# A change to a kernel

A Trainium2 kernel in raw Bass. Each change is traced through the code before it is run; then its result is given, and at the end why.

## The inputs

From the reference program:

~~~python
D_MODEL = 1024
BATCH = 1
SEQ = 256
DEPTH = 1
HEAD_DIM = 64
BLOCK_Q = 128
N_SB_HEADS = 4
DIL_PATTERNS = ((128, 1), (512, 4), (2048, 16))
N_DIL_GROUPS = len(DIL_PATTERNS)
N_DIL_HEADS = 4
N_FOX_HEADS = 4
N_DIFF_HEADS = 4
DIFF_QK_DIM = HEAD_DIM // 2
N_BRANCH = 4
BRANCH_WIDTH = 4 * HEAD_DIM
D_FF = 4 * D_MODEL
RMS_EPS = 1e-6
N_ALIBI = N_DIL_GROUPS * N_DIL_HEADS + N_DIFF_HEADS
SB_W = N_SB_HEADS * HEAD_DIM
DIL_W = N_DIL_GROUPS * N_DIL_HEADS * HEAD_DIM
FOX_W = N_FOX_HEADS * HEAD_DIM
DIFF_QK_W = N_DIFF_HEADS * 2 * DIFF_QK_DIM
DIFF_V_W = N_DIFF_HEADS * HEAD_DIM
GATE_W = N_BRANCH * D_MODEL
SPLIT_SIZES = (SB_W,) * 3 + (DIL_W,) * 3 + (FOX_W,) * 3 + (N_FOX_HEADS,) + (DIFF_QK_W, DIFF_QK_W, DIFF_V_W) + (GATE_W,)
D_IN = sum(SPLIT_SIZES)
SPLIT_OFFSETS = tuple(sum(SPLIT_SIZES[:i + 1]) for i in range(len(SPLIT_SIZES) - 1))
D_MIX = D_MODEL
ATTN_WIDTH = D_MIX // 2
CONV_WIDTH = D_MIX - ATTN_WIDTH
N_HEADS = 8
CONV_KERNEL = 31
MOBA_BLOCK = 256
def setup_inputs(seed=0):
    out = dict(first_inputs(seed))
    for name, value in second_inputs(seed + 1).items():
        if name != "x":
            out[name + "_2"] = value
    return out
def setup_inputs(seed=0):
    import zlib
    import numpy as np
    out = dict(_drawn_inputs(seed))
    spreads = {}
    factors = {'lambda_k1': 2.991,
     'lambda_q2': 5.798,
     'lambda_k2': 5.549,
     'norm1_g_2': 5.032,
     'glu_b_2': 5.659,
     'q_norm_g_2': 8.0,
     'k_norm_g_2': 8.0,
     'dw_b_2': 10.284,
     'conv_ln_g_2': 18.052,
     'conv_ln_b_2': 20.333,
     'norm2_g_2': 3.906}
    for name, (base, spread) in spreads.items():
        noise = np.random.default_rng([zlib.crc32(name.encode()), seed]).standard_normal(out[name].shape)
        drawn = base * np.exp(spread * noise) if base else spread * noise
        out[name] = __import__('jax').numpy.asarray(drawn.astype(out[name].dtype))
    for name, factor in factors.items():
        out[name] = (out[name] * factor).astype(out[name].dtype)
    return out
~~~

## The kernel

This version passes the check below. Parts that the changes do not touch are left out, as marked.

~~~python
import concourse.bass as bass
from concourse import mybir
from contextlib import ExitStack
F32 = mybir.dt.float32
F32R = mybir.dt.float32r
ALU = mybir.AluOpType
ACT = mybir.ActivationFunctionType
AX = mybir.AxisListType
D = 1024
S = 256
EPS = 1e-6
DFF1 = 4096
DFF2 = 2816
NRAW = 4
NSPL = 3
# ... lines 16 to 21 left out
CST = {}
def _layout():
# ... lines 24 to 36 left out
    for name, w in (("DD", 1536), ("MB", 384), ("UO", 256), ("LG", 128)):
# ... lines 38 to 53 left out
QP = [(c, col, dst, sc) for c in range(10) for col, kind, dst, sc in PAIRS[c] if kind == "qk"]
# ... lines 55 to 66 left out
TASKS = [("dil", h, q) for h in range(4) for q in range(2)] + [("fox", h, q) for h in range(4) for q in range(2)] \
    + [("diff", h, q) for h in range(4) for q in range(2)]
def blocks_of(n):
    kind, h, q = TASKS[n]
    return (3 if kind == "dil" else 1) * (q + 1)
def timetable1():
    bg = {s: [] for s in range(72)}
    for i, (c, col, dst, sc) in enumerate(QP):
        first = i == 0 or QP[i - 1][0] != c
        s = 4 * c + (4 if first else 6 if c == 6 else 5) if c < 8 else 43 if first else 45
        if dst in VP:
            for m in range(4):
                bg[VP[dst][m]].append(("vt", (i, m)))
            continue
        bg[s].append(("tp", i))
        bg[s + 1].append(("te", i))
    for h, a in enumerate((8, 9, 14, 15)):
        for k, name in ((0, "sz"), (1, "sm"), (2, "ss"), (4, "sc"), (5, "su"), (6, "sp"), (7, "so")):
            bg[a + k].append((name, h))
    starts = [24, 26, 28, 30, 32, 34, 36, 38]
    starts += [39, 40, 42, 43, 45, 46, 48, 49]
# ... lines 88 to 95 stand in the diff
            stages = zip((0, 1, 3, 4, 5, 6), ("z", "x", "t", "pc", "pv", "wr"))
        for k, name in stages:
            bg[a + k].append((name, n))
    bg[32].append(("fl", 0))
    bg[33].append(("fm", 0))
    bg[34].append(("fc", 0))
    bg[35].append(("fq", 0))
    for t in range(2):
        bg[56 + 3 * t].append(("tt", t))
        bg[57 + 3 * t].append(("tu", t))
        bg[68].append(("dn", t))
# ... lines 107 to 113 stand in the diff
def timetable2():
    bg = {s: [] for s in range(20)}
    bg[5] += [("gt", 0)]
    bg[6] += [("gs", 0), ("gt", 1)]
    bg[7] += [("gs", 1)]
    bg[8] += [("ut", 0), ("ug", 0)]
    bg[9] += [("ut", 1), ("ug", 1), ("ph", 0)]
    bg[10] += [("ph", 1)]
    for i, (a, b, c) in enumerate(((11, 13, 14), (12, 14, 15), (15, 17, 18), (16, 18, 19))):
        bg[a] += [("r0", i), ("ra", i)]
        bg[b].append(("r1", i))
        bg[c].append(("r2", i))
    for s, n in ((10, 7), (14, 3), (16, 2), (18, 2)):
        bg[s].append(("cv", n))
    rank = {"r1": 0, "ug": 0, "r0": 1, "ra": 1}
    for s in bg:
        bg[s].sort(key=lambda x: rank.get(x[0], 2))
    return bg
class Gate:
# ... lines 133 to 135 left out
    def wait_ge(self, sem, v):
        if v > self.had.get(sem.num, 0):
            self.e.wait_ge(sem, v)
            self.had[sem.num] = v
# ... lines 140 to 142 left out
def build(nc, ctx, x_d, w_in, w_br, w_out, w_up, w_dn, w_in2, w_out2, w_g2, w_u2, w_gu, w_d2, par_d, par2_d, cst_d, tw_d, out_d):
# ... lines 144 to 146 left out
    N0, N1 = CST["_n0"], CST["_n1"]
# ... lines 148 to 157 left out
    with ExitStack() as r1:
        qkA = sb("qkA", [128, 16, S], c=r1)
    with ExitStack() as r1:
        qk2T = sb("qk2T", [128, 12, S], c=r1)
    with ExitStack() as r2:
        Bhi = sb("Bhi", [128, 8, S], F32R, c=r2)
        Blo = sb("Blo", [128, 8, S], F32R, c=r2)
# ... lines 165 to 172 left out
        nlf = sb("nlf", [128, 2, 128], c=r1)
# ... lines 174 to 183 left out
        ust = sb("ust", [128, 2, 2, 512], c=r3)
# ... lines 185 to 203 left out
    bank = {0: b[0][:], 1: b[1][:], 2: b[2][:], 3: SS[:, 0:512], 4: SS[:, 512:1024],
            5: TT[:, 0:512], 6: TT[:, 512:1024], 7: OO[:]}
    def sem(name):
        return ctx.enter_context(nc.semaphore(name))
    d_raw = [sem(f"d_raw{i}") for i in range(NRAW)]
    d_piece = [sem(f"d_piece{i}") for i in range(4 * NPC)]
    d_x00, d_x01, d_x1, d_par, d_cst, d_cs1, d_par2, d_tw, d_tw3, d_hp, d_out = [
        sem(n) for n in ("d_x00", "d_x01", "d_x1", "d_par", "d_cst", "d_cs1", "d_par2", "d_tw", "d_tw3", "d_hp",
                         "d_out")]
    s_mm, s_xt, s_tp = sem("s_mm"), sem("s_xt"), sem("s_tp")
    s_sz, s_sc, s_spv = sem("s_sb_scores"), sem("s_sb_sums"), sem("s_sb_pv")
    s_z, s_t, s_o, s_fc = sem("s_scores"), sem("s_pturn"), sem("s_pv"), sem("s_fsum")
    s_ut, s_rt, s_cp = sem("s_uturn"), sem("s_rturn"), sem("s_convpe")
    s_az, s_at, s_ap, s_l1, s_l2 = sem("s_a_scores"), sem("s_a_turn"), sem("s_a_pv"), sem("s_ln1"), sem("s_ln2")
    s_hi, s_xh, s_ev, s_sq = sem("s_whi"), sem("s_xhi"), sem("s_evac"), sem("s_squares")
    s_lx, s_tpa, s_sl, s_sx = sem("s_lamexp"), sem("s_pair_act"), sem("s_sb_ln"), sem("s_sb_exp")
    s_e, s_pc, s_fl, s_sig, s_up = sem("s_exp"), sem("s_pcopy"), sem("s_fln"), sem("s_sigmoid"), sem("s_relu2")
    s_gs, s_rq, s_q2, s_ae, s_ac = sem("s_glusig"), sem("s_rsq"), sem("s_qk2"), sem("s_a_exp"), sem("s_a_copy")
    s_tri, s_aw, s_ln, s_sg, s_u2 = sem("s_masks"), sem("s_a_write"), sem("s_lnsilu"), sem("s_silu"), sem("s_gateup")
    s_ph = sem("s_phases")
    s_act = sem("s_act_step")
# ... lines 225 to 232 stand in the diff
        sem(n) for n in ("s_glu", "s_r4", "s_a_max", "s_a_recip", "s_convdve", "s_convfin", "s_lnnorm")]
    s_hv, s_vt, s_r1s = sem("s_hturn"), sem("s_pair_turn"), sem("s_rootscaled")
    s_dve = sem("s_dve_step")
    s_rs, s_pm, s_pg, s_pad, s_qz = [sem(n) for n in ("s_rsqrt", "s_mixadd", "s_gfin", "s_pad", "s_qzero")]
    s_pool = sem("s_pool_step")
    def pcol(name, i=0, n=1):
# ... lines 239 to 243 left out
    def c1(name, a=0, n=None):
        o, w = CST[name]
        return cs1[:, o + a:o + a + (w - a if n is None else n)]
# ... lines 247 to 253 left out
    def add_unit(src, k0, kn, c0, n):
        v = src[k0 * 128:(k0 + kn) * 128, c0:c0 + n].rearrange("(k p) n -> p k n", p=128)
        units.append((v, kn, n))
# ... lines 257 to 262 left out
    for c, (c0, n) in enumerate(CH1):
# ... lines 264 to 293 left out
    for j in range(8):
        plan_up("up", w_up, j, 512)
        if j:
            plan_down("dn", w_dn, j - 1, 4)
    plan_down("dn", w_dn, 7, 4)
    for i, (c0, n) in enumerate(CH2):
# ... lines 300 to 327 left out
    def done(*tag):
        return groups[tag] + 1
    X = {}
    for key in [("A", t, h) for t in range(2) for h in range(2)] + [("B", t, h) for h in range(2) for t in range(2)] \
            + [("M", t, h) for h in range(2) for t in range(2)] + [("N1", t, n) for t, n in ORD] \
            + [("H", j, t) for j in range(8) for t in range(2)] + [("N2", t, n) for t, n in ORD] \
# ... lines 334 to 341 stand in the diff
    SQ = {key: i for i, key in enumerate([("x", t) for t in range(2)] + [("N1", t, n) for t, n in ORD]
                                         + [("N2", t, n) for t, n in ORD]
                                         + [("F", t, n) for t, n in ORD]
                                         + [("N3", t, n) for t, n in ORD])}
    mhalf = stat(16)
    ss1, r1v, r1_ = stat(2), stat(2), stat(2)
    r1q, r1d = stat(2), stat(2)
    lamt, lame, lam, nlam, lscr = stat(2), stat(2), stat(1), stat(1), stat(64)
    ff, lf, cumq, e1 = stat(8), stat(8), stat(8), stat(8)
# ... lines 351 to 365 left out
    cdv = ust[:, 1, 0, :].rearrange("p (k t) -> p k t", k=2)
    co = ust[:, 0, :, :].rearrange("p a b -> p (a b)").rearrange("p (k t) -> p k t", k=4)
# ... lines 368 to 372 left out
    KTILE = {2: 8, 10: 4, 12: 6, 14: 10, 18: 8, 22: 4}
    def qk_parts(dst):
        if dst in KTILE:
            return [(slice(0, 128), qkA[:, KTILE[dst]:KTILE[dst] + 2, :])]
        if dst == 20:
            return [(slice(32 * b, 32 * b + 32), qB4[32 * b:32 * b + 32, :, b, :]) for b in range(4)]
        if dst in (4, 6):
            return [(slice(64 * b, 64 * b + 64), qB4[64 * b:64 * b + 64, :, 2 * b + (dst - 4) // 2, :])
# ... lines 381 to 386 stand in the diff
        side = [q[2] for q in QP if q[2] not in VP and (q[2] // 2) % 2 == (dst // 2) % 2]
        return (s_tpd, s_tpa)[(dst // 2) % 2], side.index(dst) + 1
    TP = {i: n for n, i in enumerate(i for i, q in enumerate(QP) if q[2] not in VP)}
    def read_out(c):
        mine = [i for i, q in enumerate(QP) if q[0] <= c]
        return [(s_tp, max([TP[i] + 1 for i in mine if i in TP])),
# ... lines 393 to 398 left out
    def xplace(key):
# ... lines 400 to 402 left out
        if k == "Y" and n:
            return Bhi, Blo, 2 + 2 * n, a, 2
        if k in ("B", "N1", "Y"):
            return Bhi, Blo, 4 * n, a, 4
        if k == "H":
            return hhi[:, a % 2], hlo[:, a % 2], 0, n, 4
        return hhi[:, a % 2], hlo[:, a % 2], 0, n, HC2[a]
    def turned(key):
        return (s_hv, HV[key[:2]] + 1) if key[:2] in HV else (s_xt, XT[key] + 1)
    def turned_half(key):
        k, j, t = key
        return hT[:, j % 2, 0:4 if k == "H" else HC2[j], 128 * t:128 * t + 128]
    xbank = {}
    for key in X:
        k, a, n = key
        xbank[key] = {"A": (3 if a else 5) + n, "M": 5 + a, "N1": 5 + a, "N2": 5 + a, "N3": 5 + a, "H": 5 + n,
                      "G": 5 + n}.get(k)
# ... lines 420 to 422 left out
    def _(e):
# ... lines 424 to 446 left out
        e.dma_start(cs1[:], cst_d[:, N0:N0 + N1]).then_inc(d_cs1, 16)
        at = unit_of["up", 1, 0, 0]
        for i in range(NRAW, nu):
# ... lines 450 to 454 left out
            if i == unit_of["p2", 3, 0, 0]:
                w.wait_ge(s_mm, done("dn", 7, 1, 1))
# ... lines 457 to 470 left out
    def _(e):
# ... lines 472 to 476 left out
        def turn4(dst, src, n=4):
# ... lines 478 to 480 left out
        def turn_x(key, src, n=4):
            bk = xbank[key]
            clear(bk)
            turn4(bank[bk], src, n).then_inc(s_xt, 1)
            gone[bk] = (s_xg, XG[key] + 1) if key in XG else (s_xl, X[key] + 1)
        count = [0]
        def product(tag, hi, lo, k0, t, bank_of, first, last, kr=None, at=None, cols=None):
# ... lines 488 to 491 left out
            H = whi[:, i % NSPL, 0:kn * n].rearrange("p (k n) -> p k n", k=kn)
            L = wlo[:, i % NSPL, 0:kn * n].rearrange("p (k n) -> p k n", k=kn)
# ... lines 494 to 536 left out
        def sz(h):
# ... lines 538 to 541 left out
            Q, K = qkA[:, 2 * (h % 2) + h // 2, :], qkA[:, 8 + h // 2, :]
            Z = bank[bk]
            e.matmul(Z[:, 0:256], K[:, 0:128], Q[:, 0:256], start=True, stop=True)
            e.matmul(Z[:, 256:384], K[:, 128:256], Q[:, 128:256], start=True, stop=True).then_inc(s_sz, 1)
            gone[bk] = (s_sm, h + 1)
        def sc(h, s):
# ... lines 548 to 551 left out
            R, L = bank[bk], Sb[:, h % 2, 384:768]
            e.matmul(R[:, 0:384], c1("LG"), L, start=True, stop=False)
            e.matmul(R[:, 128:256], c1("UO", 128, 128), L[:, 256:384], start=False, stop=True).then_inc(s_sc, 1)
            gone[bk] = (s_su, h + 1)
        def sp(h):
# ... lines 557 to 562 left out
            o0, o1 = bank[bk][:, 0:64], bank[bk][:, 64:128]
            e.matmul(o0, zm[:, 0:128], v[:, 0, :], start=True, stop=True)
            e.matmul(o1, zm[:, 128:256], v[:, 0, :], start=True, stop=False)
            e.matmul(o1, zm[:, 256:384], v[:, 1, :], start=False, stop=True).then_inc(s_spv, 1)
            gone[bk] = (s_so, h + 1)
        def z(n):
            kind, h, qb = TASKS[n]
            m = 128 * (qb + 1)
            qs = slice(128 * qb, 128 * qb + 128)
            pr, a = h // 2, h % 2
            if kind == "dil":
# ... lines 574 to 577 left out
                if qb:
                    clear(4)
                for g in range(3):
                    q = qkB[:, 4 * pr + 2 * a + g, qs] if g < 2 else qkA[:, 12 + 2 * a + pr, qs]
                    ins = e.matmul(SS[:, m * g:m * g + m], q, qkA[:, (4, 6, 10)[g] + pr, 0:m], start=True, stop=True)
                ins.then_inc(s_z, 1)
                gone[3] = gone[4] = (s_zf, n + 1)
                return
            bk = zbank[n] = 3 + n % 2
# ... lines 587 to 601 stand in the diff
                clear(bk)
                for c in range(2):
                    ins = e.matmul(Z[:, m * c:m * c + m], qkB[:, 4 * pr + 2 * a + c, qs], qkA[:, 4 + pr, 0:m],
                                   start=True, stop=True)
                ins.then_inc(s_z, 1)
            gone[bk] = (s_zf, n + 1)
        def pt(n, s):
            nb = blocks_of(n)
            if TASKS[n][0] == "diff":
                w.wait_ge(s_cb, n - 15)
# ... lines 612 to 622 left out
        def pv(n):
            kind, h, qb = TASKS[n]
            kn = qb + 1
            if kind == "dil":
                w.wait_ge(s_ev, 12)
                vs = [V[:, kb, 256 + 256 * g + 64 * h:320 + 256 * g + 64 * h] for g in range(3) for kb in range(kn)]
            else:
                w.wait_ge(s_ev, 16 if kind == "fox" else 20)
                o = (1024 if kind == "fox" else 1280) + 64 * h
# ... lines 632 to 635 left out
            for j, v in enumerate(vs):
                ins = e.matmul(bank[bk][:, 0:64], PT[:, n % 2, 128 * j:128 * j + 128], v, start=j == 0,
                               stop=j == len(vs) - 1)
            ins.then_inc(s_o, 1)
            gone[bk] = (s_w, n + 1)
        def fc():
            bk = obank["f"] = next_o()
            w.wait_ge(s_fm, 1)
            clear(bk)
# ... lines 645 to 651 stand in the diff
            key = ("B", t, half)
            xbank[key] = next_t()
            if half == 0:
                w.wait_ge(s_so, 4)
                w.wait_ge(s_w, 8)
            else:
                w.wait_ge(s_w, 16)
                w.wait_ge(s_dn, t + 1)
            turn_x(key, ys[:, t, 512 * half:512 * half + 512])
# ... lines 661 to 680 left out
        for c in range(18):
            for q, (ui, t) in enumerate(order1(c)):
# ... lines 683 to 689 left out
                if c == 0 and q == 0:
                    w.wait_ge(d_x1, 16)
                    for h in range(2):
                        turn_x(("A", 1, h), xr[:, 1, 512 * h:512 * h + 512])
                stages1(4 * c + q)
        gone[0], gone[1] = (s_ev, 35), (s_ev, 36)
        for hf in range(2):
            for n in range(4):
                for t in range(2):
# ... lines 699 to 702 left out
                    product(("br", hf, n, t), Bhi, Blo, 4 * (n // 2), t, lambda c0, bk=bk: bank[bk], True, True,
                            range(2 * (n % 2), 2 * (n % 2) + 2))
                    gone[bk] = (s_mix, 2 * hf + t + 1) if n == 3 else (s_gm, g + 1)
                if hf == 1 and n < 2:
                    w.wait_ge(s_mix, n + 1)
                    turn_x(("M", n, 0), ys[:, n, 0:512])
        def turn_res(name, t, n):
            key = (name, t, n)
            base = {"N1": 0, "N2": 4, "N3": 8}[name]
            w.wait_ge(s_res, base + ORD.index((t, n)) + 1)
            turn_x(key, xr[:, t, 512 * n:512 * n + 512])
        for n in range(2):
            for t in range(2):
# ... lines 716 to 719 left out
                if n == 1 and t == 0:
                    for t_ in range(2):
                        w.wait_ge(s_mix, 2 + t_ + 1)
                        turn_x(("M", t_, 1), ys[:, t_, 512:1024])
        for k, (t, n) in enumerate(ORD):
# ... lines 725 to 728 left out
            if k:
                turn_res("N1", *ORD[k - 1])
        def up(name, j, src, hi, lo, tail=None):
            for q, (ui, t) in enumerate(PLAIN):
                bk = 1 + t
                if src:
                    w.wait_ge(s_xl, X[src, t, ui] + 1)
                if ui == 0:
                    clear(bk)
                product((name, j, ui, t), hi, lo, 4 * ui, t, lambda c0, bk=bk: bank[bk], ui == 0, ui == 1)
                if tail:
                    tail(q)
        def down(name, j, key, last, tail=None):
            hi, lo = hhi[:, j % 2], hlo[:, j % 2]
            for k, (n, t) in enumerate(PLAIN):
                bk = W_ACC[t, n]
                w.wait_ge(s_xl, X[key, j, t] + 1)
                if j == 0:
                    clear(bk)
                product((name, j, n, t), hi, lo, 0, t, lambda c0, bk=bk: bank[bk], j == 0, last)
                if last:
                    gone[bk] = (s_res, 4 + k + 1)
# ... lines 751 to 768 stand in the diff
            w.wait_ge(s_ev, 36 + (2 if c == 0 else 0) + i + 1)
            clear(bk)
            turn4(bank[bk], ys[:, i, 512 * c:512 * c + 512]).then_inc(s_ut, 1)
            gone[bk] = (s_gs, i + 1) if c else (s_ug, i + 1)
        def rturn(i):
            w.wait_ge(s_ra, i + 1)
# ... lines 775 to 792 left out
        def az(h):
# ... lines 794 to 796 left out
            Z, q, k = bank[bk], qk2T[:, 4 * (h % 2) + h // 2, :], qk2T[:, 8 + h // 2, :]
            w.wait_ge(s_tri, 1)
            e.matmul(Z[:, 0:128], q[:, 0:128], k[:, 0:128], start=True, stop=False)
            e.matmul(Z[:, 0:128], identR[:], triR[:], start=False, stop=True)
            e.matmul(Z[:, 128:384], q[:, 128:256], k, start=True, stop=False)
            e.matmul(Z[:, 256:384], identR[:], triR[:], start=False, stop=True).then_inc(s_az, 1)
# ... lines 803 to 912 left out
        for t in range(2):
            w.wait_ge(s_xl, X["G", 5, t] + 1)
# ... lines 915 to 918 left out
    def _(e):
        w = Gate(e)
        n_own = [0]
        def own(ins):
            ins.then_inc(s_act, 1)
            n_own[0] += 1
            return n_own[0]
# ... lines 926 to 1021 left out
        def x(n):
            kind, h, qb = TASKS[n]
            i, m = n % 8, 128 * (qb + 1)
            w.wait_ge(s_m, n + 1)
            if kind == "diff":
                for c in range(2):
                    P = Sb[:, n % 2, m * c:m * c + m]
                    ins = e.activation(P, P, ACT.Exp, bias=stat_m[i][:, c:c + 1], accum_out=stat_s[i][:, c:c + 1])
            else:
                P = Sb[:, n % 2, 0:128 * blocks_of(n)]
# ... lines 1032 to 1039 left out
        def fl():
# ... lines 1041 to 1045 left out
            e.activation(e1, e1, ACT.Ln, bias=1.0).then_inc(s_fl, 1)
# ... lines 1047 to 1091 left out
        def norm_turn(name, t, n, o):
            base = {"N1": 0, "N3": 8}[name]
            w.wait_ge(s_res, base + ORD.index((t, n)) + 1)
            if name == "N1":
# ... lines 1096 to 1104 left out
        def out_proj(name, norm, o):
# ... lines 1106 to 1113 left out
            for k, (t, n) in enumerate(ORD):
# ... lines 1115 to 1118 left out
        out_proj("wo", "N1", o2)
        def relu2(j, t):
            o = ust[:, j % 2, t, :]
            w.wait_ge(s_mm, done("up", j, 1, t))
            w.wait_ge(s_rs, RS["r2"] + 1)
            if j >= 2:
                w.wait_ge(*turned(("H", j - 2, t)))
            k = own(e.activation(o, bank[1 + t], ACT.Relu, scale=r2_[:, t:t + 1]))
            w.wait_ge(s_act, k)
            e.activation(o, o, ACT.Square).then_inc(s_up, 1)
        def hidden_hi(j):
            for t in range(2):
                if j >= 2:
                    w.wait_ge(s_mm, done("dn", j - 2, 1, 1))
                if ("H", j) in HV:
                    w.wait_ge(*turned(("H", j, t)))
                    x_hi(("H", j, t), turned_half(("H", j, t)))
                else:
                    x_hi(("H", j, t))
        for j in range(8):
            for q, (ui, t) in enumerate(PLAIN):
                if j == 0 and q == 0:
# ... lines 1141 to 1147 stand in the diff
            if j:
                for k, (n, t) in enumerate(PLAIN):
# ... lines 1150 to 1156 stand in the diff
        def fin_square(t, n):
            w.wait_ge(s_pg, ORD.index((t, n)) + 1)
            square("F", t, n, xr[:, t, 512 * n:512 * n + 512], o4)
        def turn2(t, n):
            w.wait_ge(s_res, 4 + ORD.index((t, n)) + 1)
            square("N2", t, n, xr[:, t, 512 * n:512 * n + 512], o3)
            gained(("N2", t, n))
        for k, (t, n) in enumerate(ORD):
            if k:
                turn2(*ORD[k - 1])
            after("dn", 7, n, t)
        def evac2(i, t):
# ... lines 1169 to 1173 left out
            elif i in (2, 3):
                o = ust[:, i - 2, t, :]
# ... lines 1176 to 1194 left out
        def r0(i):
            w.wait_ge(s_ev, 36 + 4 + i + 1)
            w.wait_ge(s_var, RS[f"q{i - 2}"] + 1 if i > 1 else 0)
            e.activation(tg[:, i % 2, :], ust[:, i // 2, i % 2, :], ACT.Square).then_inc(s_rq, 1)
# ... lines 1199 to 1209 left out
        def am(h):
            Z, P = bank[zbank["a", h]], S2[:, h % 3, :]
# ... lines 1212 to 1215 left out
            e.activation(P[:, 128:384], Z[:, 128:384], ACT.Exp, bias=nm[:, 1:2], accum_out=l[:, 1:2]).then_inc(s_ae, 1)
# ... lines 1217 to 1286 left out
        def gated_hi(j):
            for t in range(2):
                if j >= 2:
                    w.wait_ge(s_mm, done("d2", j - 2, 1, 1))
                if ("G", j) in HV:
                    w.wait_ge(*turned(("G", j, t)))
# ... lines 1293 to 1319 left out
    def _(e):
        w = Gate(e)
        n_own = [0]
        def own(ins):
            ins.then_inc(s_dve, 1)
            n_own[0] += 1
            return n_own[0]
        def split_lo(i):
# ... lines 1328 to 1330 left out
            e.tensor_tensor(wlo[:, s, 0:m], raw[:, r, 0:m], whi[:, s, 0:m].bitcast(F32), ALU.subtract).then_inc(s_lo, 1)
        def piece_lo(i, k):
# ... lines 1333 to 1335 left out
            e.tensor_tensor(wlo[:, i, a], raw[:, i, a], whi[:, i, a].bitcast(F32), ALU.subtract).then_inc(s_lo, 1)
# ... lines 1337 to 1342 left out
        def x_lo(key, src=None):
# ... lines 1344 to 1348 left out
            e.tensor_tensor(pl, src, ph.bitcast(F32), ALU.subtract).then_inc(s_xl, 1)
        def x_gain(key, col, dst):
# ... lines 1351 to 1353 left out
            e.tensor_tensor(dst, ps, col.unsqueeze(2).broadcast_to([128, 4, 128]), ALU.mult).then_inc(s_xg, 1)
        def variance(key, v, src, count):
            e.tensor_scalar(v, src, 1.0 / count, EPS, ALU.mult, ALU.add).then_inc(s_var, 1)
# ... lines 1357 to 1382 left out
        k = own(e.tensor_tensor(lscr, par[:, lo_:lo_ + 64], par[:, lo_ + 64:lo_ + 128], ALU.mult))
        w.wait_ge(s_dve, k)
# ... lines 1385 to 1387 left out
        e.tensor_scalar(r1q, r1_, 0.125, None, ALU.mult)
        e.tensor_scalar(r1d, r1_, 32 ** -0.5, None, ALU.mult).then_inc(s_r1s, 1)
        e.tensor_tensor(gg, pcol("g_fin", 0, 8), pcol("g_n1", 0, 8), ALU.mult)
        w.wait_ge(s_lx, 1)
        k = own(e.tensor_tensor(lam, lame[:, 0:1], lame[:, 1:2], ALU.subtract))
        w.wait_ge(s_dve, k)
        k_nlam = own(e.tensor_scalar(nlam, lam, -1.0, -0.2, ALU.mult, ALU.add))
        def flogit(t):
            w.wait_ge(s_ev, 2 * 7 + t + 1)
            w.wait_ge(s_rs, RS["r1"] + 1)
            e.scalar_tensor_tensor(out=ff[:, 4 * t:4 * t + 4], in0=bank[t][:, 256:260], scalar=r1_[:, t:t + 1],
                                   in1=pcol("b_f", 0, 4), op0=ALU.mult, op1=ALU.add).then_inc(s_f, 1)
        def te(i):
# ... lines 1401 to 1406 left out
            for rows, q in qk_parts(dst):
                ins = e.tensor_scalar(q, src[rows], sc, None, ALU.mult)
            ins.then_inc(s_tpd, 1)
        def vt(i, m):
            c, col, dst, sc = QP[i]
            w.wait_ge(s_ev, 2 * c + 2)
# ... lines 1413 to 1424 stand in the diff
            elif dst in (4, 6):
                tile = qB4[row, :, 2 * (m // 2) + (dst - 4) // 2, :]
            else:
                o = (12 if dst == 8 else 0) + 2 * (m // 2)
                tile = qkA[row, o:o + 2, :]
# ... lines 1430 to 1434 left out
        def sm(h):
            w.wait_ge(d_cs1, 32)
            w.wait_ge(s_sz, h + 1)
            w.wait_ge(s_spv, h - 1)
            e.tensor_tensor(Sb[:, h % 2, 0:384], bank[zbank["sb", h]][:, 0:384], c1("MB"), ALU.add).then_inc(s_sm, 1)
# ... lines 1440 to 1443 left out
        def su(h):
            zm = Sb[:, h % 2, 0:384]
            w.wait_ge(s_sc, h + 1)
            e.tensor_tensor(zm, zm, bank[tbank["sb", h]][:, 0:384], ALU.subtract).then_inc(s_su, 1)
        def so(h):
            w.wait_ge(s_spv, h + 1)
            for qb in range(2):
                ins = e.tensor_copy(ys[:, qb, 64 * h:64 * h + 64], bank[obank["sb", h]][:, 64 * qb:64 * qb + 64])
            ins.then_inc(s_so, 1)
        def z(n):
            kind, h, qb = TASKS[n]
            i, m = n % 8, 128 * (qb + 1)
            off = 128 * qb
            nm = stat_m[i]
            w.wait_ge(d_cs1, 32)
            w.wait_ge(s_z, n + 1)
# ... lines 1460 to 1462 left out
            if kind == "dil":
                P = Sb[:, n % 2, 0:3 * m]
                for g in range(3):
                    ins = e.scalar_tensor_tensor(
                        out=P[:, m * g:m * g + m], in0=c1("DD", 384 * g + off, m), scalar=-SL_DIL[g][h],
                        in1=SS[:, m * g:m * g + m], op0=ALU.mult, op1=ALU.add)
            elif kind == "fox":
                w.wait_ge(s_fq, 1)
                P = Sb[:, n % 2, 0:m]
                ins = e.scalar_tensor_tensor(
                    out=P, in0=bank[zbank[n]][:, 0:m], scalar=cumq[:, 4 * qb + h:4 * qb + h + 1],
                    in1=maskF[:, 256 - m:256], op0=ALU.add, op1=ALU.add)
            else:
                P = Sb[:, n % 2, 0:2 * m]
                for c in range(2):
                    ins = e.scalar_tensor_tensor(
                        out=P[:, m * c:m * c + m], in0=c1("DD", 1152 + off, m), scalar=-SL_DIFF[h],
                        in1=bank[zbank[n]][:, m * c:m * c + m], op0=ALU.mult, op1=ALU.add)
            ins.then_inc(s_zf, 1)
            w.wait_ge(s_zf, n + 1)
            if kind == "diff":
                e.tensor_reduce(nm, P.rearrange("p (c k) -> p c k", c=2), AX.X, ALU.max, negate=True).then_inc(s_m, 1)
            else:
                e.tensor_reduce(nm[:, 0:1], P, AX.X, ALU.max, negate=True).then_inc(s_m, 1)
        def cb(n):
            kind, h, qb = TASKS[n]
            i, m = n % 8, 128 * (qb + 1)
            P, co, l = Sb[:, n % 2, 0:2 * m], lc[i], stat_s[i]
            w.wait_ge(s_e, n + 1)
            k = own(e.reciprocal(co, l[:, 1:2]))
            w.wait_ge(s_dve, max(k, k_nlam))
            k = own(e.scalar_tensor_tensor(out=co, in0=co, scalar=l[:, 0:1], in1=nlam, op0=ALU.mult, op1=ALU.mult))
            w.wait_ge(s_dve, k)
            e.scalar_tensor_tensor(out=P[:, 0:m], in0=P[:, m:2 * m], scalar=co, in1=P[:, 0:m], op0=ALU.mult,
                                   op1=ALU.add).then_inc(s_cb, 1)
        k_rl = {}
        def recip(n):
            w.wait_ge(s_e, n + 1)
            k_rl[n] = own(e.reciprocal(stat_l[n % 8], stat_s[n % 8][:, 0:1]))
        def wr(n):
            kind, h, qb = TASKS[n]
            o = {"dil": 256, "fox": 512, "diff": 768}[kind] + 64 * h
            w.wait_ge(s_o, n + 1)
            w.wait_ge(s_dve, k_rl[n])
# ... lines 1507 to 1525 stand in the diff
            k = own(e.tensor_tensor(nsq[:], yd, yd, ALU.mult))
            w.wait_ge(s_dve, k)
            k = own(e.tensor_reduce(rs4[t], nsq[:].rearrange("p (h d) -> p h d", h=4), AX.X, ALU.add))
            w.wait_ge(s_dve, k)
            variance(f"d{t}", rv4[t], rs4[t], 64)
        def de(t):
            y3 = ys[:, t, 768:1024].rearrange("p (h d) -> p h d", h=4)
            w.wait_ge(s_rs, RS[f"d{t}"] + 1)
            k = own(e.tensor_tensor(y3, y3, rr4[t].unsqueeze(2).broadcast_to([128, 4, 64]), ALU.mult))
            w.wait_ge(s_dve, k)
            e.scalar_tensor_tensor(out=y3, in0=y3, scalar=0.8,
                                   in1=pcol("g_diff", 0, 64).unsqueeze(1).broadcast_to([128, 4, 64]),
                                   op0=ALU.mult, op1=ALU.mult).then_inc(s_dn, 1)
        def stages1(s):
            for name, i in BG1[s]:
                if name == "te":
                    te(i)
                elif name == "vt":
                    vt(*i)
# ... lines 1545 to 1550 left out
                elif name == "so":
                    so(i)
# ... lines 1553 to 1555 left out
                    cb(i)
                elif name == "pc":
                    recip(i)
                elif name == "wr":
                    wr(i)
                elif name == "fm":
# ... lines 1562 to 1569 stand in the diff
                    de(i)
                elif name == "tu":
                    x_lo(("B", i % 2, i // 2))
        for c in range(18):
            for q, (ui, t) in enumerate(order1(c)):
                before("p1", c, ui, t) if c or q else None
# ... lines 1576 to 1580 left out
        def gated(hf, n, t):
# ... lines 1582 to 1587 left out
            if n == 0:
                w.wait_ge(s_xt, XT["B", t, hf] + 1)
                e.tensor_tensor(mx, sg, bk, ALU.mult).then_inc(s_gm, 1)
                return
            if n < 3:
                e.tensor_tensor(sg, sg, bk, ALU.mult).then_inc(s_gm, 1)
                return
            e.tensor_tensor(bk, sg, bk, ALU.mult).then_inc(s_gm, 1)
# ... lines 1596 to 1619 left out
        def out_proj(name, norm, base, gain):
# ... lines 1621 to 1634 left out
            for k, (t, n) in enumerate(ORD):
# ... lines 1636 to 1642 left out
        out_proj("wo", "N1", 0, "g_mlp")
        def stats(key, o, sq):
# ... lines 1645 to 1647 left out
            k = own(e.tensor_tensor(sm_, o2v[:, :, 0], o2v[:, :, 1], ALU.add))
            w.wait_ge(s_dve, k)
            variance(key, v, sm_, D)
        def tables():
            w.wait_ge(d_par2, 16)
            for qk in range(2):
                g = par2[:, 1024 + 64 * qk:1088 + 64 * qk]
                for t in range(2):
                    o = (qk * 2 + t) * 64
                    e.tensor_tensor(RT[:, o:o + 64], par2[:, 1152 + 64 * t:1216 + 64 * t], g, ALU.mult)
                    e.tensor_tensor(RT2[:, o:o + 32], par2[:, 1280 + 64 * t:1312 + 64 * t], g[:, 32:64], ALU.mult)
                    ins = e.tensor_tensor(RT2[:, o + 32:o + 64], par2[:, 1312 + 64 * t:1344 + 64 * t], g[:, 0:32],
                                          ALU.mult)
            ins.then_inc(s_rr, 1)
        def turn_part(key, m, landed_h):
            k, j = key
            nk = 4 if k == "H" else HC2[j]
            w.wait_ge(*landed_h)
            src = ust[:, j % 2, :, 0:128 * nk].rearrange("p t (k c) -> p t k c", k=nk)
            dst = hT[:, j % 2, 0:nk, :].rearrange("p k (t q) -> p t k q", t=2)
            for i in range(4):
                ins = e.transpose(dst[32 * m:32 * m + 32, :, :, 32 * i:32 * i + 32],
                                  src[32 * i:32 * i + 32, :, :, 32 * m:32 * m + 32])
            if m == 3:
                ins.then_inc(s_hv, 1)
        def hidden_lo(j):
            for t in range(2):
                if j >= 2:
                    w.wait_ge(s_mm, done("dn", j - 2, 1, 1))
                x_lo(("H", j, t), turned_half(("H", j, t)) if ("H", j) in HV else None)
# ... lines 1678 to 1684 stand in the diff
                if j == 0 and q == 0:
                    gained(("N1", 1, 1), pcol("g_mlp", 4, 4))
                    stats("r2", o2, SQ["N1", 1, 1] + 1)
            if j == 2:
                tables()
# ... lines 1690 to 1697 stand in the diff
            gained(("N2", t, n), gg[:, 4 * n:4 * n + 4], between)
        w.wait_ge(s_sq, SQ["N1", 1, 1] + 1)
        for k, (t, n) in enumerate(ORD):
            w.wait_ge(s_mm, done("dn", 7, n, t))
            residual(4, t, n)
            if k:
                turn2(*ORD[k - 1], lambda: before("dn", 7, n, t))
            else:
                before("dn", 7, n, t)
        def stats2():
# ... lines 1708 to 1714 left out
            k = own(e.tensor_tensor(r3s, r3_, r3_, ALU.mult))
            w.wait_ge(s_dve, k)
            k = own(e.tensor_tensor(sm_, sm_, r3s, ALU.mult))
            w.wait_ge(s_dve, k)
            variance("r4", v, sm_, D)
            for t in range(2):
                ins = e.tensor_scalar(xr[:, t, :], xr[:, t, :], r3_[:, t:t + 1], None, ALU.mult)
            k_x = own(ins)
            w.wait_ge(s_rs, RS["r4"] + 1)
            e.tensor_tensor(r4_, r3_, r, ALU.mult).then_inc(s_rv, 1)
            return k_x
        def r0(i):
            w.wait_ge(s_rq, i + 1)
            k = own(e.tensor_reduce(rp8[i], tg[:, i % 2, :].rearrange("p (h d) -> p h d", h=8), AX.X, ALU.add))
            w.wait_ge(s_dve, k)
            variance(f"q{i}", rpv[i], rp8[i], 64)
        k_ra = {}
        def ra(i):
            qk, t = i // 2, i % 2
            w1, w2 = rope_buf(i)
            o3_ = ust[:, qk, t, :].rearrange("p (h d) -> p h d", h=8)
# ... lines 1736 to 1743 left out
            e.tensor_tensor(w13, o3_, cA, ALU.mult)
            e.tensor_tensor(w23[:, :, 0:32], o3_[:, :, 32:64], sA, ALU.mult)
            k = own(e.tensor_tensor(w23[:, :, 32:64], o3_[:, :, 0:32], sB, ALU.mult))
            w.wait_ge(s_dve, k)
            k_ra[i] = own(e.tensor_tensor(w1, w1, w2, ALU.add))
        def r1(i):
            w13 = rope_buf(i)[0].rearrange("p (h d) -> p h d", h=8)
            w.wait_ge(s_dve, k_ra[i])
            w.wait_ge(s_rs, RS[f"q{i}"] + 1)
            e.tensor_tensor(w13, w13, rpr[i].unsqueeze(2).broadcast_to([128, 8, 64]), ALU.mult).then_inc(s_ra, 1)
        def ug(t):
# ... lines 1755 to 1762 left out
            for k in range(2, 4):
                ins = e.scalar_tensor_tensor(
# ... lines 1765 to 1769 left out
        def conv(n):
            for i in range(n_tap[0], min(n_tap[0] + n, 62)):
# ... lines 1772 to 1774 left out
                w.wait_ge(s_dve, k_tap[k])
# ... lines 1776 to 1781 left out
                else:
                    ev = lambda a: a.rearrange("p (u r) -> p r u", r=2)
                    e.scalar_tensor_tensor(out=cdv[:, k, :].rearrange("p (r u) -> p r u", r=2), in0=ev(x), scalar=tap,
                                           in1=ev(ca[:, k, :]), op0=ALU.mult, op1=ALU.add).then_inc(s_ca, 1)
            n_tap[0] += n
        def am(h):
            Z = bank[zbank["a", h]]
# ... lines 1789 to 1791 left out
            e.tensor_reduce(nm[:, 1:2], Z[:, 128:384], AX.X, ALU.max, negate=True).then_inc(s_am, 1)
# ... lines 1793 to 1829 left out
        def ln():
            for p in range(2):
                w.wait_ge(s_l1, p + 1)
                k = own(e.bn_stats(bs[p], bank[NBK[p]]))
                w.wait_ge(s_dve, k)
                k = own(e.bn_aggr(mv[p], bs[p]))
                w.wait_ge(s_dve, k)
                variance(f"l{p}", lnv[p], mv[p][:, 1:2], 1)
            for p in range(2):
                w.wait_ge(s_rs, RS[f"l{p}"] + 1)
                e.tensor_scalar(ys[:, p, 512:1024], bank[NBK[p]], mv[p][:, 0:1], lnr[p], ALU.subtract,
                                ALU.mult).then_inc(s_lv, 1)
        w.wait_ge(s_dve, k_x)
        out_proj("wo2", "N3", 8, "g_n2")
        def gate_up(j, t):
# ... lines 1845 to 1849 left out
            if j >= 2:
                w.wait_ge(*turned(("G", j - 2, t)))
            e.scalar_tensor_tensor(out=ust[:, j % 2, t, 0:n], in0=src, scalar=r5_[:, t:t + 1],
                                   in1=ys[:, t, 0:n], op0=ALU.mult, op1=ALU.mult).then_inc(s_u2, 1)
        def gated_lo(j):
            for t in range(2):
                if j >= 2:
                    w.wait_ge(s_mm, done("d2", j - 2, 1, 1))
                x_lo(("G", j, t), turned_half(("G", j, t)) if ("G", j) in HV else None)
        for j in range(6):
            for q, (ui, t) in enumerate(PLAIN):
                before("g", j, ui, t)
                if j == 1:
                    turn_part(("G", 0), q, (s_u2, 2))
                if j > 1 and q == 0:
                    turn_part(("G", j - 1), 3, (s_u2, 2 * j))
# ... lines 1866 to 1872 left out
            for q, (ui, t) in enumerate(PLAIN if j < 5 else []):
# ... lines 1874 to 1878 left out
            if j:
                for k, (n, t) in enumerate(PLAIN):
# ... lines 1881 to 1883 left out
                    if j < 5 and k:
                        turn_part(("G", j), k - 1, (s_u2, 2 * j + 2))
                    if j == 5 and k in (1, 2):
                        turn_part(("G", 5), 2 * k - 2, (s_u2, 12))
                        turn_part(("G", 5), 2 * k - 1, (s_u2, 12))
# ... lines 1889 to 1897 left out
    def _(e):
        w = Gate(e)
        e.memset(mhalf, -0.5).then_inc(s_pool, 1)
        w.wait_ge(s_pool, 1)
        def root(key, r, v, n):
            w.wait_ge(s_var, RS[key] + 1)
            e.tensor_tensor(r, v, mhalf[:, 0:n], ALU.pow).then_inc(s_rs, 1)
        root("r1", r1_, r1v, 2)
# ... lines 1906 to 1911 stand in the diff
            root(f"d{t}", rr4[t], rv4[t], 4)
        for hf in range(2):
            for n in (1, 2):
                for t in range(2):
                    mx = ys[:, t, 512 * hf:512 * hf + 512]
                    sg = gates[:, t, 1024 * n + 512 * hf:1024 * n + 512 * hf + 512]
# ... lines 1918 to 1926 left out
        w.wait_ge(s_mm, done("up", 7, 1, 1))
        e.memset(qk2T[:, 0:8, :], 0.0).then_inc(s_qz, 1)
        w.wait_ge(d_par2, 16)
        for t, n in ORD:
# ... lines 1931 to 1933 left out
            e.tensor_tensor(xs, xs, par2[:, 512 * n:512 * n + 512], ALU.mult).then_inc(s_pg, 1)
# ... lines 1935 to 1941 left out
def _constants():
# ... lines 1943 to 1948 left out
    for window, dil in ((128, 1), (512, 4), (2048, 16), (10 ** 9, 1)):
        blocks = []
        for qo, ko in ((0, 0), (128, 0), (128, 128)):
            dist = (q[:, None] + qo) - (q[None, :] + ko)
            ok = (dist >= 0) & (dist % dil == 0) & (dist <= window)
            blocks.append(np.where(ok, dist, 1e30).astype(np.float32))
        DDs.append(np.concatenate(blocks, axis=1))
# ... lines 1956 to 1958 left out
    UO = np.concatenate([(kk <= qq).astype(np.float32), np.ones((128, 128), np.float32)], axis=1)
    LG = (kk >= qq).astype(np.float32)
    return ident, np.concatenate([maskF] + DDs + [MB, UO, LG], axis=1).astype(np.float32)
# ... lines 1962 to 1988 left out
def kernel(**inputs):
# ... lines 1990 to 1994 left out
    row = lambda v: np.broadcast_to(v.reshape(1, -1), (128, v.size))
# ... lines 1996 to 2014 left out
    args, ins = [], {}
    for name, v in arrays.items():
        v = np.ascontiguousarray(v)
        ins["in_" + name] = v
        args.append(nc.dram_tensor("in_" + name, v.shape, mybir.dt.from_np(v.dtype), kind="ExternalInput").ap())
    args.append(nc.dram_tensor("out_0", (S, D), F32, kind="ExternalOutput").ap())
# ... lines 2021 to 2023 left out
~~~

## The check

Each version is built for the chip and then run in the instruction-level simulator with its race detector on. The run must end, and the outputs must be finite and agree with the reference within bounds. A version can fail by a data race, a semaphore race, a deadlock, NaN or inf, wrong values, a read of memory that it has not written, or a refusal by the build. The simulator fills memory that was never written with NaN and refuses most reads of bytes that still belong to an earlier tile.

## Change 1, to the kernel above

~~~diff
--- before.py
+++ after.py
@@ -88,8 +88,6 @@
     starts += [51, 52, 54, 55, 57, 58, 60, 61]
     for n, a in enumerate(starts):
         kind, h, q = TASKS[n]
-        if kind == "fox" and q == 0:
-            bg[a - 1].append(("nl", h))
         if kind == "diff":
             stages = zip(range(7), ("z", "x", "cb", "t", "pc", "pv", "wr"))
         else:
@@ -107,7 +105,7 @@
         bg[69].append(("de", t))
         bg[70].append(("tt", 2 + t))
         bg[71].append(("tu", 2 + t))
-    rank = {"wr": 0, "so": 0, "fq": 0, "nl": 0, "vt": 2}
+    rank = {"wr": 0, "so": 0, "fq": 0, "vt": 2}
     for s in bg:
         bg[s].sort(key=lambda x: rank.get(x[0], 1))
     return bg
@@ -225,8 +223,9 @@
     s_lo, s_xg, s_xl, s_var, s_lam = sem("s_wlo"), sem("s_xgain"), sem("s_xlo"), sem("s_var"), sem("s_lam")
     s_f, s_tpd, s_sm, s_ss, s_su, s_so = [
         sem(n) for n in ("s_flogit", "s_pair_dve", "s_sb_mask", "s_sb_soft", "s_sb_sub", "s_sb_out")]
-    s_zf, s_m, s_cb, s_w, s_fm, s_fq, s_nl = [
-        sem(n) for n in ("s_bias", "s_max", "s_combine", "s_write", "s_fmin", "s_fcum", "s_nlf")]
+    s_zf, s_m, s_cb, s_w, s_fm, s_fq = [
+        sem(n) for n in ("s_bias", "s_max", "s_combine", "s_write", "s_fmin", "s_fcum")]
+    s_one, s_nz = sem("s_ones_rows"), sem("s_nlf_zero")
     s_dn, s_gm, s_mix, s_res, s_rr, s_ra = [
         sem(n) for n in ("s_diffnorm", "s_gated", "s_mixed", "s_resid", "s_ropetab", "s_roped")]
     s_ug, s_rv, s_am, s_al, s_ca, s_cf, s_lv = [
@@ -334,8 +333,8 @@
             + [("Y", t, h) for h in range(3) for t in range(2)] + [("N3", t, n) for t, n in ORD] \
             + [("G", j, t) for j in range(6) for t in range(2)]:
         X[key] = len(X)
-    HV = {("H", j): i for i, j in enumerate(range(1, 7))}
-    HV.update({("G", j): 6 + i for i, j in enumerate(range(6))})
+    HV = {("H", j): j for j in range(8)}
+    HV.update({("G", j): 8 + j for j in range(6)})
     XT = {key: i for i, key in enumerate(k for k in X if not (k[0] == "Y" and k[2]) and k[:2] not in HV)}
     XG = {key: i for i, key in enumerate(k for k in X if k[0] in ("A", "N1", "N2", "N3"))}
     RS = {key: i for i, key in enumerate(["r1", "d0", "d1", "r2", "r3", "r4", "q0", "q1", "q2", "q3", "l0", "l1", "r5"])}
@@ -381,6 +380,8 @@
                     for b in range(2)]
         o = 12 if dst == 8 else 0
         return [(slice(64 * b, 64 * b + 64), qkA[64 * b:64 * b + 64, o + 2 * b:o + 2 * b + 2, :]) for b in range(2)]
+    def fox_k(h):
+        return qkA[:, 8 + h // 2 if h % 2 else 6 + 4 * (h // 2), :]
     def pair_done(dst):
         if dst in VP:
             return s_vt, list(VP).index(dst) + 1
@@ -587,15 +588,11 @@
             Z = bank[bk]
             if kind == "fox":
                 w.wait_ge(s_fq, 1)
-                w.wait_ge(s_nl, h + 1)
+                w.wait_ge(s_one, 1)
                 w.wait_ge(*pair_done(16))
                 w.wait_ge(*pair_done(18))
                 clear(bk)
-                e.matmul(Z[:, 0:m], qkA[:, 2 * a + pr, qs], qkA[:, 8 + pr, 0:m], start=True, stop=False)
-                ins = e.matmul(Z[:, 0:m], nlf[:, 0, :], c1("UO", 0, m), start=False, stop=qb == 0)
-                if qb:
-                    ins = e.matmul(Z[:, 128:256], nlf[:, 1, :], c1("UO", 0, 128), start=False, stop=True)
-                ins.then_inc(s_z, 1)
+                e.matmul(Z[:, 0:m], qkA[:, 2 * a + pr, qs], fox_k(h)[:, 0:m], start=True, stop=True).then_inc(s_z, 1)
             else:
                 w.wait_ge(*pair_done(20))
                 w.wait_ge(*pair_done(22))
@@ -645,7 +642,10 @@
             o0, o1 = bank[bk][:, 0:4], bank[bk][:, 64:68]
             e.matmul(o0, c1("UO", 0, 128), lf[:, 0:4], start=True, stop=True)
             e.matmul(o1, c1("UO", 128, 128), lf[:, 0:4], start=True, stop=False)
-            e.matmul(o1, c1("UO", 0, 128), lf[:, 4:8], start=False, stop=True).then_inc(s_fc, 1)
+            e.matmul(o1, c1("UO", 0, 128), lf[:, 4:8], start=False, stop=True)
+            R = bank[bk][:, 128:384]
+            e.matmul(R, nlf[:, 0, :], c1("UO", 0, 256), start=True, stop=False)
+            e.matmul(R[:, 128:256], nlf[:, 1, :], c1("UO", 0, 128), start=False, stop=True).then_inc(s_fc, 1)
             gone[bk] = (s_fq, 1)
         def tt(i):
             t, half = i % 2, i // 2
@@ -751,18 +751,10 @@
                 if tail:
                     tail(k)
         for j in range(8):
-            def turn_h(j=j):
-                for t in range(2):
-                    w.wait_ge(s_up, 2 * j + t + 1)
-                    turn_x(("H", j, t), ust[:, j % 2, t, :])
-            if j == 0:
-                up("up", 0, "N1", Bhi, Blo, lambda q: turn_res("N1", 1, 1) if q == 0 else None)
-            else:
-                up("up", j, "N1", Bhi, Blo, (lambda q: last_h() if q == 1 else None) if j == 1 else None)
-            last_h = turn_h
+            up("up", j, "N1", Bhi, Blo, (lambda q: turn_res("N1", 1, 1) if q == 0 else None) if j == 0 else None)
             gone[1], gone[2] = (s_up, 2 * j + 1), (s_up, 2 * j + 2)
             if j:
-                down("dn", j - 1, "H", False, (lambda k: turn_h() if k == 2 else None) if j == 7 else None)
+                down("dn", j - 1, "H", False)
         down("dn", 7, "H", True, lambda k: k and turn_res("N2", *ORD[k - 1]))
         def ut(i, c):
             bk = tbank["u", c, i] = next_t()
@@ -1141,7 +1133,7 @@
                     norm_turn("N1", 1, 1, o2)
                     gained(("N1", 1, 1))
                 after("up", j, ui, t)
-                if j and q == 1:
+                if j and q == (2 if j == 1 else 1):
                     hidden_hi(j - 1)
                 if q == 3:
                     relu2(j, 0)
@@ -1150,7 +1142,7 @@
                     if k == 0:
                         relu2(j, 1)
                     after("dn", j - 1, n, t)
-                    if j == 7 and k == 2:
+                    if j == 7 and k == 3:
                         hidden_hi(7)
             else:
                 relu2(j, 1)
@@ -1413,12 +1405,16 @@
             w.wait_ge(s_qz, 2 if dst == 20 else 1)
             if dst in (16, 18):
                 w.wait_ge(s_sz, 4)
+            if dst == 18:
+                w.wait_ge(s_z, 4)
             if dst in (20, 22):
                 w.wait_ge(s_z, 8)
             a = 1024 + 512 * (c % 6) + col
             src = gates[:, :, a:a + 256].rearrange("p t (j x) -> p t j x", j=2)
             row = slice(32 * m, 32 * m + 32)
-            if dst in KTILE:
+            if dst == 18 and m < 2:
+                tile = qkA[row, 6:11:4, :]
+            elif dst in KTILE:
                 tile = qkA[row, KTILE[dst]:KTILE[dst] + 2, :]
             elif dst == 20:
                 tile = qB4[row, :, m, :]
@@ -1507,19 +1503,24 @@
             e.tensor_scalar(ys[:, qb, o:o + 64], bank[obank[n]][:, 0:64], stat_l[n % 8], None, ALU.mult).then_inc(s_w, 1)
         def fm():
             w.wait_ge(s_fl, 1)
-            e.scalar_tensor_tensor(out=lf, in0=ff, scalar=0.0, in1=e1, op0=ALU.min, op1=ALU.subtract).then_inc(s_fm, 1)
+            k = own(e.scalar_tensor_tensor(out=lf, in0=ff, scalar=0.0, in1=e1, op0=ALU.min, op1=ALU.subtract))
+            w.wait_ge(s_dve, k)
+            w.wait_ge(s_nz, 1)
+            l4 = lf.rearrange("p (t h) -> p t h", t=2)
+            n4 = nlf[:].rearrange("p t (i x) -> p t i x", i=4)
+            e.tensor_scalar(n4[:, :, 0:2, 0], l4[:, :, 1:4:2], -1.0, None, ALU.mult)
+            e.tensor_scalar(n4[:, :, 2:4, 0], l4[:, :, 0:3:2], -1.0, None, ALU.mult).then_inc(s_fm, 1)
         def fq():
             w.wait_ge(s_fc, 1)
             bk = bank[obank["f"]]
             e.tensor_copy(cumq[:, 0:4], bk[:, 0:4])
-            e.tensor_copy(cumq[:, 4:8], bk[:, 64:68]).then_inc(s_fq, 1)
-        def nl(h):
-            w.wait_ge(s_fm, 1)
-            w.wait_ge(s_z, 8 + 2 * h)
-            for t in range(2):
-                ins = e.tensor_scalar(nlf[:, t, :], c1("UO", 128, 128), lf[:, 4 * t + h:4 * t + h + 1], -1.0,
-                                      ALU.mult, ALU.mult)
-            ins.then_inc(s_nl, 1)
+            e.tensor_copy(cumq[:, 4:8], bk[:, 64:68])
+            w.wait_ge(s_sz, 4)
+            w.wait_ge(s_z, 4)
+            for i, h in enumerate((1, 3, 0, 2)):
+                r = 0 if h % 2 else 64
+                ins = e.tensor_copy(fox_k(h)[r:r + 1, :], bk[32 * i:32 * i + 1, 128:384])
+            ins.then_inc(s_fq, 1)
         def dn(t):
             yd = ys[:, t, 768:1024]
             w.wait_ge(s_w, 24)
@@ -1562,8 +1563,6 @@
                     fm()
                 elif name == "fq":
                     fq()
-                elif name == "nl":
-                    nl(i)
                 elif name == "dn":
                     dn(i)
                 elif name == "de":
@@ -1678,7 +1677,10 @@
         for j in range(8):
             for q, (ui, t) in enumerate(PLAIN):
                 before("up", j, ui, t)
-                if ("H", j - 1) in HV and q == 0:
+                if j == 1 and q < 3:
+                    for m in ((0,), (1, 2), (3,))[q]:
+                        turn_part(("H", 0), m, (s_up, 2))
+                if j > 1 and q == 0:
                     turn_part(("H", j - 1), 3, (s_up, 2 * j))
                 if j and q == 2:
                     hidden_lo(j - 1)
@@ -1690,8 +1692,11 @@
             if j:
                 for k, (n, t) in enumerate(PLAIN):
                     before("dn", j - 1, n, t)
-                    if ("H", j) in HV and k:
+                    if j < 7 and k:
                         turn_part(("H", j), k - 1, (s_up, 2 * j + 2))
+                    if j == 7 and k in (1, 2):
+                        turn_part(("H", 7), 2 * k - 2, (s_up, 16))
+                        turn_part(("H", 7), 2 * k - 1, (s_up, 16))
                     if j == 7 and k == 3:
                         hidden_lo(7)
         def turn2(t, n, between=None):
@@ -1906,6 +1911,10 @@
         for o in (0, 12):
             e.memset(qkA[:, o:o + 4, :], 0.0)
         e.memset(qkB[:], 0.0).then_inc(s_qz, 1)
+        e.memset(nlf[:], 0.0).then_inc(s_nz, 1)
+        w.wait_ge(s_sz, 4)
+        e.memset(qkA[64:65, 0:2, :], 1.0)
+        e.memset(qkA[0:1, 2:4, :], 1.0).then_inc(s_one, 1)
         w.wait_ge(s_z, 8)
         e.memset(qkB[:], 0.0).then_inc(s_qz, 1)
         for t in range(2):
~~~

### Trace

1. Hunks in order.
- `timetable1`: drops the `("nl", h)` stage and its rank.
- Semaphores: `s_nl` goes; `s_one`, `s_nz` come.
- `HV`: H chunks 0..7 (was 1..6); G offsets 8+j; `XT` loses four H keys.
- `fox_k(h)`: new view of `qkA`.
- TensorE `z`, fox: waits `s_one`; one matmul against `fox_k(h)`.
- TensorE `fc`: two more matmuls into columns 128:384 from `nlf`.
- TensorE up loop: `turn_h` removed.
- ScalarE: `hidden_hi(0)` moves to q=2; `hidden_hi(7)` to k=3.
- VectorE `vt`: dst 18 waits `s_z` 4; m<2 goes to `qkA[row, 6:11:4]`.
- VectorE `fm`, `fq`: fill `nlf`; copy four rows into `fox_k`; `nl` removed.
- VectorE: `turn_part` for H0 and H7.
- GpSimd: zeroes `nlf`; ones into `qkA[64:65, 0:2]` and `qkA[0:1, 2:4]`.

2. Fox layout. `fox_k` gives slots 6, 8, 10, 9 for h = 0..3. The source of dst 18 has j=0,1; rows 0..63 (m<2) go to slots 6 and 10, the keys of heads 0 and 2; rows 64..127 go to slots 8, 9, heads 1 and 3. Queries sit at `2 * a + pr`: heads 0, 2 in slots 0, 1 (data rows 0..63, `qk_parts`), heads 1, 3 in slots 2, 3 (rows 64..127). The ones land at row 64 of slots 0, 1 and row 0 of slots 2, 3, matching `r = 0 if h % 2 else 64`. The other rows of the padded halves are zero from `e.memset(qkA[:, o:o + 4, :], 0.0)`, so stale finite keys there contribute nothing. The layout is consistent.

3. Values. `n4[:, :, 0:2, 0]` takes heads 1, 3 and `n4[:, :, 2:4, 0]` heads 0, 2, so `nlf` columns 0, 32, 64, 96 hold -lf. `R` rows 0, 32, 64, 96 then hold the negated running sum: block 0 against triangle plus ones over 256 columns, block 1 added on 128:256. `enumerate((1, 3, 0, 2))` reads row 32·i in the same order. The new `start=True` follows the finished `o0` and `o1` groups; the Trainium skill page "PSUM — Partial Sum Buffer" states that the first matmul of a group clears bits and leaves data. `R`'s first matmul sets bits on all its columns, so the second accumulates. Columns 128:384 do not touch 0:4 or 64:68. Copy start partitions are 0, 32, 64, 96 in and 0 or 64 out, fp32, one PSUM input.

4. Old readers of slots 6 and 10. Dilated scores read `qkA[:, (4, 6, 10)[g] + pr]`; pr=0 is tasks 0..3. `vt` and `fq` both wait `s_z` 4, which closes that. Slots 8, 9 were read by `sz`; both wait `s_sz` 4. The writers of slots 6 and 10 in `qk_parts` precede those scores. In `fq`, rows 64 (slots 6, 10) and 0 (slots 8, 9) are disjoint from the rows `vt` writes. TensorE reads behind `s_fq` 1 and `pair_done(18)`. `s_fq` rides on the last copy in VectorE's FIFO queue. Can `s_z` 4 be reached? Task 3 scores at step 30, `fq` sits at 35. The `VP` steps for dst 18 are left out.

5. `nlf`. The GpSimd memset increments `s_nz`; `fm` waits `s_nz` 1 before writing, and waits `s_dve` k before reading `lf`. `fc` waits `s_fm` 1, now on the last `nlf` write. `nlf` is written once, so the dropped `s_z, 8 + 2 * h` wait guards nothing any more. The memset has no wait for earlier owners of those bytes; the allocation around `nlf` (in `r1`) is left out.

6. The ones. GpSimd runs the zero memset on `qkA[:, 0:4]`, later `w.wait_ge(s_sz, 4)`, then writes rows 64 and 0 over bytes it zeroed. Is the second write ordered after the first? GpSimd never waits `s_qz` itself. The chain runs through others: `sz` reads slots 0..3, whose zero halves it needs, and `vt` shows `w.wait_ge(s_qz, ...)` before writing pairs; the waits of `sz` (538 to 541) and `te` are left out. `s_sz` 4 also orders the write after all reads by `sz`. `vt` for dst 16 writes `qkA[row, o:o + 2]` with `o = 2 * (m // 2)`: rows 0..63 in slots 0, 1 and rows 64..127 in slots 2, 3, disjoint from the ones. The fox `z` waits `s_one` 1. The later `root("d0")` on GpSimd comes after, so the new wait on `s_sz` (done by step 15) blocks nothing needed earlier; `root("r1")` precedes it.

7. `s_hv` counts. `turn_part` increments at m=3: H0 at j=1, q=2 (count 1); Hj, j=1..6, at j+1, q=0 (count j+1); H7 at k=2 (count 8); G follow at 9..14. `turned` gives `HV + 1`, which matches. H1 gets m=0..2 at j=1, k=1..3 and m=3 at j=2. H7 gets m=0,1 at k=1 and 2,3 at k=2; all four parts are covered.

8. Cycles at j=1. VectorE waits `s_up` 2 at q=0 after `before("up", 1, 0, 0)`. ScalarE issues `relu2(0, 1)` in the `else` branch of j=0, needing only `done("up", 0, 1, 1)` and `r2`, both from j=0 work. ScalarE's `hidden_hi(0)` at q=2 waits `s_hv` 1, which VectorE raises at q=2 after `before("up", 1, q2)`. With `PLAIN` ordered as `hidden_lo` and the H1 path at (VectorE q=0, ScalarE q=1) suggest, ScalarE has issued `after` for q=0..2 first, so VectorE's weight splits up to q=2 are not held behind it. `hidden_lo(0)` follows at the same q=2 and needs ScalarE's hi, which comes on `s_hv` 1. TensorE waits `s_xl` for H0 only in `down("dn", 0)`. `before` and `after` are left out.

9. Cycles at j=7. ScalarE issues `relu2(7, 1)` at k=0, so `s_up` 16 arrives without VectorE's k≥1 work. `hidden_hi(7)` at k=3 waits `s_hv` 8 from VectorE k=2 and `done("dn", 5, 1, 1)`. `hidden_lo(7)` at VectorE k=3 follows. No loop forms.

10. `hT` hazards. Slot 1 for H7 was last read by `hidden_hi(5)` (ScalarE, j=6) and `hidden_lo(5)` (VectorE, j=6). `s_up` 16 comes later in ScalarE's queue than the former; the latter is ordered through TensorE, which waits its `s_xl` in `down("dn", 5)` before `up` 7, as for H6 over H4. H2 now overwrites slot 0 after H0: `s_up` 6 follows `hidden_hi(0)`. The first write of slot 0 moves from j=2, k=1 to j=1, q=0, and the last H read, of slot 1, moves to the end of j=7. Does `hT` share bytes with something live then? By `s_up` 2, `up` 0 and all mixing before it are finished. `memset(qk2T[:, 0:8])` waits only `done("up", 7, 1, 1)`, and `hT` slot 1 is now used after that; `qk2T` overlays `qkA`, and `hT`'s allocation is left out. `relu2(2, t)` waits `turned(("H", 0, t))`, now `s_hv` 1, guarding `ust` slot 0. The G0 write to `ust` and `evac2` follow `dn` 7, which needs H7's lo, hence its turn.

11. Removed `turn_x` for H0, H7: banks 5, 6 keep `gone` from the N1 turns until N2; `XT` is recomputed for every user.

12. Weighing. The printed lines show no certain fault. The riskiest new accesses are the ones written over GpSimd's own zeros and the row copies into slots 6 and 10, closed by `w.wait_ge(s_sz, 4)` and `w.wait_ge(s_z, 4)`. The remaining risk is a race through unseen overlays of `nlf` or `hT`. The forecast is a pass.

Verdict before the run: it passes the check (chance of passing: 66 in 100).

### Result

The version failed with a data race.

~~~text
RaceCondition: Serialization hazard (Pool instruction with Q7 core 4 writing SBUF partitions 64-79 then Pool instruction with Q7 core 0 writing SBUF partitions 64-79): the earlier instruction is Pool instruction #11 and engine Pool is only synchronized with Pool instructions through #10 when the current instruction issues; two Q7 cores both reading, or both writing, the same 16 SBUF partitions at the same time can corrupt data and hang the Pool engine (seen on trn2 hardware). Make the Pool engine wait for the earlier instruction's completion before it issues the current one.
Earlier instruction:
I-7019 :  PL Memset out=[dt.float32@nlf_set:[[256, 128], [1, 256]]] mode=Const constant=0  update:S[s_nlf_zero]++1
Current instruction:
I-7021 :  PL Memset wait:S[s_sb_scores]>=4 out=[dt.float32@qkA_set+262144:[[4096, 1], [1, 512]]] mode=Const constant=1065353216 
~~~

## Trying a fix

Step 6 of the trace orders the ones only against the `qkA` zeros and the readers. The message pairs the ones with another Pool memset. The earlier one, I-7019, is `e.memset(nlf[:], 0.0)`: it starts at partition 0, so core 4 serves partitions 64-79. The current one, I-7021, is `e.memset(qkA[64:65, 0:2, :], 1.0)`: cores are counted from its start partition 64, so core 0 writes there. The awaited `s_sb_scores` 4 brings Pool's knowledge only through #10, and `nlf` is #11; nothing before `fm` waits for `s_nlf_zero`. The added line `e.memset(nlf[:], 0.0)` set it off. Pool must itself wait `s_nz` 1 before the ones. The same slip follows: the next `e.memset(qkB[:], 0.0)` puts core 4 on partitions 64-79 after core 0 wrote there, and `s_z` 8 counts dilated scores, which do not wait `s_one`. It needs `s_one` 1.

~~~diff
--- before.py
+++ after.py
@@ -1914,6 +1914,8 @@
         e.memset(nlf[:], 0.0).then_inc(s_nz, 1)
         w.wait_ge(s_sz, 4)
+        w.wait_ge(s_nz, 1)
         e.memset(qkA[64:65, 0:2, :], 1.0)
         e.memset(qkA[0:1, 2:4, :], 1.0).then_inc(s_one, 1)
+        w.wait_ge(s_one, 1)
         w.wait_ge(s_z, 8)
         e.memset(qkB[:], 0.0).then_inc(s_qz, 1)
~~~

Pool now waits for the `nlf` zeros before core 0 touches partitions 64-79, and for both ones writes before the full `qkB` memset. Both semaphores are raised by earlier Pool instructions, so no cycle or count changes. The two ones memsets both run on core 0. What remains is a second fault hidden by this early stop, in the overlays of `nlf` or `hT` or in the moved turns; that keeps the chance below certainty. Chance of passing: 80 in 100.

The patched version passed the check.

The run confirms that `w.wait_ge(s_nz, 1)` and `w.wait_ge(s_one, 1)` together clear the check, which then finds no further fault; the patched version was not run on a chip. It cures the fault. The `s_one` hunk was not tested alone, so its need rests on the core rule. The patch gives up only Pool's freedom to overlap these memsets; the change stays whole.

## Why change 1 failed

The rule that decides the case is the message's: two Q7 cores must not write the same 16 partitions at once, even in different tensors. The Trainium skill page "GPSIMD Engine Reference" warns that consecutive Pool instructions are no barrier between cores. The message reports corruption and hangs on trn2. Before the change, the printed Pool memsets here all started at partition 0, so each core kept to its own partitions from one to the next.

The trace in hindsight. Step 6 went wrong. It asked whether the ones were ordered after the zero memset of the same bytes, and answered "The chain runs through others". It assumed that only shared bytes matter and never examined the GpSimd instruction directly before. Step 5 checked `s_nz` against `fm` alone.

Step 6's "The fox `z` waits `s_one` 1" holds: that increment rides on the second ones memset, and the patched version passed with this wait unchanged. Step 12 named the right instruction as risky but closed it with a wait that does not cover the `nlf` memset. The `s_hv` counts of step 7 recount correctly.

To carry over. In raw Bass, count the Q7 cores of each operand of a GpSimd memset or elementwise instruction from that operand's start partition. Where two such instructions, adjacent or not, put different cores on the same 16 partitions and both read or both write there, check that a wait of GpSimd, direct or through another engine, or an explicit drain of GpSimd covers the earlier one's completion before the later one issues, even when the tensors differ.
